# Weighted sum of the two expert outputs moved to TensorE, with output stores waited for one block later

A Trainium2 kernel in raw Bass, reviewed for correctness before it was run.

## The reference

~~~python
import math
import jax
import jax.numpy as jnp
from jax import lax
import numpy as np
D_MODEL = 1024
BATCH = 1
SEQ = 128
DEPTH = 1
DEC_BATCH = 1
DEC_SEQ = 512
PAST_LEN = 128
GRID_W = 64
RMS_EPS = 1e-6
S5_WIDTH = D_MODEL // 2
S5_GROUP = 16
S5_GROUPS = S5_WIDTH // S5_GROUP
S5_STATE = 64
HG_HEADS = 4
HG_DK = 128
HG_DV = (D_MODEL // 2) // HG_HEADS
HG_WIDTH = HG_HEADS * HG_DV
HG_KW = HG_HEADS * HG_DK
HG_CHUNK = 64
N_EXPERTS = 16
N_GROUPS = 4
EXPERTS_PER_GROUP = N_EXPERTS // N_GROUPS
TOP_K = 2
D_FF = D_MODEL
MOE_BLOCK = 128
IN_COLS = S5_WIDTH + 3 * HG_KW + 2 * HG_WIDTH + 2 * D_MODEL
IN_SPLITS = (S5_WIDTH, S5_WIDTH + HG_KW, S5_WIDTH + 2 * HG_KW, S5_WIDTH + 3 * HG_KW,
             S5_WIDTH + 3 * HG_KW + HG_WIDTH, S5_WIDTH + 3 * HG_KW + 2 * HG_WIDTH,
             S5_WIDTH + 3 * HG_KW + 2 * HG_WIDTH + D_MODEL)
kernel_name = 'hybrid_s5_hgrn2_moe_diffusion_step'
def rmsnorm(x, w):
    xf = x.astype(jnp.float32)
    y = xf * lax.rsqrt(jnp.mean(xf * xf, axis=-1, keepdims=True) + RMS_EPS)
    return y.astype(x.dtype) * w
def adaln(cvec, w_ada, b_ada):
    m = jax.nn.silu(cvec) @ w_ada + b_ada
    return jnp.split(m[:, None, :], 6, axis=-1)
def grid_pos_embed(rows, dtype):
    f32 = jnp.float32
    r = jnp.repeat(jnp.arange(rows, dtype=f32), GRID_W)
    col = jnp.tile(jnp.arange(GRID_W, dtype=f32), rows)
    quarter = D_MODEL // 4
    omega = 1.0 / (10000.0 ** (jnp.arange(quarter, dtype=f32) / quarter))
    def axis_embed(p):
        ang = p[:, None] * omega[None, :]
        return jnp.concatenate([jnp.sin(ang), jnp.cos(ang)], axis=-1)
    return jnp.concatenate([axis_embed(r), axis_embed(col)], axis=-1).astype(dtype)
def s5_scan(bu, lam_bar):
    a = jnp.broadcast_to(lam_bar, bu.shape)
    def combine(e1, e2):
        a1, b1 = e1
        a2, b2 = e2
        return a1 * a2, a2 * b1 + b2
    return lax.associative_scan(combine, (a, bu), axis=1)[1]
def s5_mixer(u, h0, lam_re, lam_im, log_step, b_re, b_im, c_re, c_im, s5_d, w_glu, b_glu):
    f32 = jnp.float32
    bsz, L, _ = u.shape
    uf = u.astype(f32).reshape(bsz, L, S5_GROUPS, S5_GROUP)
    uc = uf.astype(jnp.complex64)
    b_c = lax.complex(b_re.astype(f32), b_im.astype(f32))
    c_c = lax.complex(c_re.astype(f32), c_im.astype(f32))
    total = None
    finals = []
    for d in range(2):
        lam = lax.complex(jnp.minimum(lam_re[d].astype(f32), -1e-4), lam_im[d].astype(f32))
        step = jnp.exp(log_step[d].astype(f32))[:, None]
        lam_bar = jnp.exp(lam * step)
        b_bar = ((lam_bar - 1.0) / lam)[:, :, None] * b_c
        ud = uc if d == 0 else uc[:, ::-1]
        bu = jnp.einsum('blgc,gpc->blgp', ud, b_bar)
        if h0 is not None:
            bu = bu.at[:, 0].add(lam_bar * h0[:, d])
        st = s5_scan(bu, lam_bar)
        finals.append(st[:, -1])
        st = st if d == 0 else st[:, ::-1]
        total = st if total is None else total + st
    y = jnp.einsum('gcp,blgp->blgc', c_c, total).real + s5_d.astype(f32) * uf
    g = jax.nn.gelu(y.reshape(bsz, L, S5_WIDTH))
    out = g * jax.nn.sigmoid(g @ w_glu.astype(f32) + b_glu.astype(f32))
    return out.astype(u.dtype), jnp.stack(finals, axis=1)
def gla_chunked(q, k, v, logf, h0):
    bsz, L, H, _ = q.shape
    dv = v.shape[-1]
    n = L // HG_CHUNK
    def chunks(t):
        return t.reshape(bsz, n, HG_CHUNK, H, t.shape[-1]).transpose(1, 0, 3, 2, 4)
    tri = jnp.tril(jnp.ones((HG_CHUNK, HG_CHUNK), dtype=bool))[:, :, None]
    def step(S, blk):
        qb, kb, vb, gb = blk
        bcum = jnp.cumsum(gb, axis=2)
        rel = bcum[:, :, :, None, :] - bcum[:, :, None, :, :]
        decay = jnp.exp(jnp.where(tri, rel, -jnp.inf))
        att = jnp.einsum('bhtd,bhsd,bhtsd->bhts', qb, kb, decay)
        o = jnp.einsum('bhts,bhsv->bhtv', att, vb) + jnp.einsum('bhtd,bhdv->bhtv', qb * jnp.exp(bcum), S)
        btot = bcum[:, :, -1:]
        S = S * jnp.exp(btot[:, :, 0])[..., None] + jnp.einsum('bhsd,bhsv->bhdv', kb * jnp.exp(btot - bcum), vb)
        return S, o
    S, o = lax.scan(step, h0, (chunks(q), chunks(k), chunks(v), chunks(logf)))
    return o.transpose(1, 0, 3, 2, 4).reshape(bsz, L, H, dv), S
def hgrn2_mixer(q_in, f_fwd, f_bwd, i_in, g_out, h0, lb, norm_w):
    f32 = jnp.float32
    bsz, L, _ = q_in.shape
    q = jax.nn.silu(q_in.astype(f32).reshape(bsz, L, HG_HEADS, HG_DK)) * (HG_DK ** -0.5)
    v = i_in.astype(f32).reshape(bsz, L, HG_HEADS, HG_DV)
    total = None
    finals = []
    for d, f_raw in enumerate((f_fwd, f_bwd)):
        f = lb[d] + (1.0 - lb[d]) * jax.nn.sigmoid(f_raw.astype(f32))
        f = f.reshape(bsz, L, HG_HEADS, HG_DK)
        k, logf = 1.0 - f, jnp.log(f)
        args = (q, k, v, logf) if d == 0 else (q[:, ::-1], k[:, ::-1], v[:, ::-1], logf[:, ::-1])
        s0 = jnp.zeros((bsz, HG_HEADS, HG_DK, HG_DV), f32) if h0 is None else h0[:, d]
        o, S = gla_chunked(*args, s0)
        finals.append(S)
        o = o if d == 0 else o[:, ::-1]
        total = o if total is None else total + o
    o = total * lax.rsqrt(jnp.mean(total * total, axis=-1, keepdims=True) + RMS_EPS)
    o = o.reshape(bsz, L, HG_WIDTH) * norm_w.astype(f32) * jax.nn.silu(g_out.astype(f32))
    return o.astype(q_in.dtype), jnp.stack(finals, axis=1)
def moe_ffn(x, router_w, router_b, w_gate, w_up, w_down):
    f32 = jnp.float32
    n_tok, dm = x.shape
    scores = jax.nn.sigmoid(x.astype(f32) @ router_w.astype(f32))
    sel = (scores + router_b.astype(f32)).reshape(n_tok, N_GROUPS, EXPERTS_PER_GROUP)
    group_score = lax.top_k(sel, 2)[0].sum(-1)
    best = jnp.argmax(group_score, axis=-1)
    in_group = jnp.take_along_axis(sel, best[:, None, None], axis=1)[:, 0]
    _, local = lax.top_k(in_group, TOP_K)
    expert = best[:, None] * EXPERTS_PER_GROUP + local
    wts = jnp.take_along_axis(scores, expert, axis=1)
    wts = wts / jnp.sum(wts, axis=-1, keepdims=True)
    n_slots = n_tok * TOP_K
    flat_e = expert.reshape(-1)
    order = jnp.argsort(flat_e)
    e_sorted = flat_e[order]
    counts = jnp.zeros((N_EXPERTS,), jnp.int32).at[flat_e].add(1)
    padded = (counts + MOE_BLOCK - 1) // MOE_BLOCK * MOE_BLOCK
    pad_end = jnp.cumsum(padded)
    pad_start = pad_end - padded
    raw_start = jnp.cumsum(counts) - counts
    dest = pad_start[e_sorted] + jnp.arange(n_slots, dtype=jnp.int32) - raw_start[e_sorted]
    n_blocks = -(-n_slots // MOE_BLOCK) + N_EXPERTS
    tok = order // TOP_K
    xb = jnp.zeros((n_blocks * MOE_BLOCK, dm), x.dtype).at[dest].set(x[tok])
    blk_expert = jnp.minimum(
        jnp.searchsorted(pad_end, jnp.arange(n_blocks, dtype=jnp.int32) * MOE_BLOCK, side='right'),
        N_EXPERTS - 1)
    def expert_block(args):
        xe, e = args
        return (jax.nn.silu(xe @ w_gate[e]) * (xe @ w_up[e])) @ w_down[e]
    yb = lax.map(expert_block, (xb.reshape(n_blocks, MOE_BLOCK, dm), blk_expert)).reshape(-1, dm)
    y_slot = yb[dest] * wts.reshape(-1)[order][:, None].astype(x.dtype)
    return jax.ops.segment_sum(y_slot, tok, num_segments=n_tok)
def trunk_layer(x, cvec, s5_h0, hg_h0, lb, w_ada, b_ada, norm1_w, norm2_w, w_in,
                lam_re, lam_im, log_step, b_re, b_im, c_re, c_im, s5_d, w_glu, b_glu,
                hg_norm_w, w_br_s5, w_br_hg, w_out, router_w, router_b, w_gate, w_up, w_down):
    shift1, scale1, gate1, shift2, scale2, gate2 = adaln(cvec, w_ada, b_ada)
    h = rmsnorm(x, norm1_w) * (1.0 + scale1) + shift1
    u, q_in, f_fwd, f_bwd, i_in, g_out, gate_s5, gate_hg = jnp.split(h @ w_in, IN_SPLITS, axis=-1)
    y_s5, s5_fin = s5_mixer(u, s5_h0, lam_re, lam_im, log_step, b_re, b_im, c_re, c_im, s5_d, w_glu, b_glu)
    y_hg, hg_fin = hgrn2_mixer(q_in, f_fwd, f_bwd, i_in, g_out, hg_h0, lb, hg_norm_w)
    merged = jax.nn.sigmoid(gate_s5) * (y_s5 @ w_br_s5) + jax.nn.sigmoid(gate_hg) * (y_hg @ w_br_hg)
    x = x + gate1 * (merged @ w_out)
    h = rmsnorm(x, norm2_w) * (1.0 + scale2) + shift2
    bsz, L, _ = x.shape
    ffn = moe_ffn(h.reshape(bsz * L, D_MODEL), router_w, router_b, w_gate, w_up, w_down)
    x = x + gate2 * ffn.reshape(bsz, L, D_MODEL)
    return x, s5_fin, hg_fin
def setup_inputs(seed: int = 0) -> dict:
    key = jax.random.key(seed)
    ks = iter(jax.random.split(key, 40))
    f32 = jnp.float32
    def nrm(shape, scale):
        return scale * jax.random.normal(next(ks), shape, f32)
    G, P = S5_GROUPS, S5_STATE
    n_idx = jnp.arange(P, dtype=f32)
    return {
        'x_prompt': nrm((BATCH, SEQ, D_MODEL), 1.0),
        'x_sample': nrm((DEC_BATCH, DEC_SEQ, D_MODEL), 1.0),
        'state_s5_re': nrm((DEC_BATCH, DEPTH, 2, G, P), 0.3),
        'state_s5_im': nrm((DEC_BATCH, DEPTH, 2, G, P), 0.3),
        'state_hg': nrm((DEC_BATCH, DEPTH, 2, HG_HEADS, HG_DK, HG_DV), 0.3),
        'c': nrm((DEC_BATCH, D_MODEL), 1.0),
        'c_ctx': nrm((D_MODEL,), 1.0),
        'w_ada': nrm((DEPTH, D_MODEL, 6 * D_MODEL), 0.5 * D_MODEL ** -0.5),
        'b_ada': nrm((DEPTH, 6 * D_MODEL), 0.01),
        'norm1_w': 1.0 + nrm((DEPTH, D_MODEL), 0.01),
        'norm2_w': 1.0 + nrm((DEPTH, D_MODEL), 0.01),
        'w_in': nrm((DEPTH, D_MODEL, IN_COLS), D_MODEL ** -0.5),
        's5_lam_re': -0.5 + nrm((DEPTH, 2, G, P), 0.01),
        's5_lam_im': math.pi * n_idx + nrm((DEPTH, 2, G, P), 0.01),
        's5_log_step': jax.random.uniform(next(ks), (DEPTH, 2, G), f32, math.log(1e-3), math.log(1e-1)),
        's5_b_re': nrm((DEPTH, G, P, S5_GROUP), (2 * S5_GROUP) ** -0.5),
        's5_b_im': nrm((DEPTH, G, P, S5_GROUP), (2 * S5_GROUP) ** -0.5),
        's5_c_re': nrm((DEPTH, G, S5_GROUP, P), (2 * P) ** -0.5),
        's5_c_im': nrm((DEPTH, G, S5_GROUP, P), (2 * P) ** -0.5),
        's5_d': nrm((DEPTH, G, S5_GROUP), 0.5),
        's5_w_glu': nrm((DEPTH, S5_WIDTH, S5_WIDTH), S5_WIDTH ** -0.5),
        's5_b_glu': nrm((DEPTH, S5_WIDTH), 0.01),
        'hg_lb_logits': nrm((DEPTH, 2, HG_KW), 0.1),
        'hg_norm_w': 1.0 + nrm((DEPTH, HG_WIDTH), 0.01),
        'w_br_s5': nrm((DEPTH, S5_WIDTH, D_MODEL), S5_WIDTH ** -0.5),
        'w_br_hg': nrm((DEPTH, HG_WIDTH, D_MODEL), HG_WIDTH ** -0.5),
        'w_out': nrm((DEPTH, D_MODEL, D_MODEL), D_MODEL ** -0.5),
        'router_w': nrm((D_MODEL, N_EXPERTS), D_MODEL ** -0.5),
        'router_b': nrm((N_EXPERTS,), 0.01),
        'moe_w_gate': nrm((DEPTH, N_EXPERTS, D_MODEL, D_FF), D_MODEL ** -0.5),
        'moe_w_up': nrm((DEPTH, N_EXPERTS, D_MODEL, D_FF), D_MODEL ** -0.5),
        'moe_w_down': nrm((DEPTH, N_EXPERTS, D_FF, D_MODEL), D_FF ** -0.5),
        'norm_f_w': 1.0 + nrm((D_MODEL,), 0.01),
    }
def reference(x_prompt, x_sample, state_s5_re, state_s5_im, state_hg, c, c_ctx, w_ada, b_ada,
              norm1_w, norm2_w, w_in, s5_lam_re, s5_lam_im, s5_log_step, s5_b_re, s5_b_im,
              s5_c_re, s5_c_im, s5_d, s5_w_glu, s5_b_glu, hg_lb_logits, hg_norm_w, w_br_s5,
              w_br_hg, w_out, router_w, router_b, moe_w_gate, moe_w_up, moe_w_down, norm_f_w):
    f32 = jnp.float32
    probs = jax.nn.softmax(hg_lb_logits.astype(f32), axis=0)
    lower_bounds = jnp.cumsum(probs, axis=0) - probs[0]
    rows = x_sample.shape[1] // GRID_W
    xs = x_sample + grid_pos_embed(rows, x_sample.dtype)[None]
    xp = x_prompt
    new_s5, new_hg = [], []
    for l in range(DEPTH):
        lw = (lower_bounds[l], w_ada[l], b_ada[l], norm1_w[l], norm2_w[l], w_in[l],
              s5_lam_re[l], s5_lam_im[l], s5_log_step[l], s5_b_re[l], s5_b_im[l], s5_c_re[l], s5_c_im[l],
              s5_d[l], s5_w_glu[l], s5_b_glu[l], hg_norm_w[l], w_br_s5[l], w_br_hg[l], w_out[l],
              router_w, router_b, moe_w_gate[l], moe_w_up[l], moe_w_down[l])
        xp, s5_fin, hg_fin = trunk_layer(xp, c_ctx[None], None, None, *lw)
        new_s5.append(s5_fin)
        new_hg.append(hg_fin)
        s5_h0 = lax.complex(state_s5_re[:, l].astype(f32), state_s5_im[:, l].astype(f32))
        xs, _, _ = trunk_layer(xs, c, s5_h0, state_hg[:, l].astype(f32), *lw)
    y_prompt = rmsnorm(xp, norm_f_w)
    y_sample = rmsnorm(xs, norm_f_w)
    s5_all = jnp.stack(new_s5, axis=1)
    new_state_s5_re = s5_all.real.astype(state_s5_re.dtype)
    new_state_s5_im = s5_all.imag.astype(state_s5_im.dtype)
    new_state_hg = jnp.stack(new_hg, axis=1).astype(state_hg.dtype)
    return (y_prompt, y_sample, new_state_s5_re, new_state_s5_im, new_state_hg)
_drawn_inputs = setup_inputs
def setup_inputs(seed=0):
    import zlib
    import numpy as np
    out = dict(_drawn_inputs(seed))
    spreads = {}
    factors = {'state_s5_re': 4.221,
     'state_s5_im': 3.894,
     'state_hg': 25.378,
     'b_ada': 2.894,
     'norm1_w': 5.432,
     'norm2_w': 3.853,
     's5_lam_re': 23.486,
     's5_c_re': 4.122,
     's5_c_im': 4.676,
     's5_w_glu': 3.43,
     's5_b_glu': 8.0,
     'hg_norm_w': 8.0,
     'norm_f_w': 29.385}
    for name, (base, spread) in spreads.items():
        noise = np.random.default_rng([zlib.crc32(name.encode()), seed]).standard_normal(out[name].shape)
        drawn = base * np.exp(spread * noise) if base else spread * noise
        out[name] = jnp.asarray(drawn.astype(out[name].dtype))
    for name, factor in factors.items():
        out[name] = (out[name] * factor).astype(out[name].dtype)
    return out
~~~

## The kernel before

This version passed the check below.

Parts that the change does not touch are left out, as marked.

~~~python
import numpy as np
import concourse.bass as bass
from concourse import mybir
from contextlib import ExitStack
F32 = mybir.dt.float32
I32 = mybir.dt.int32
U8 = mybir.dt.uint8
ALU = mybir.AluOpType
ACT = mybir.ActivationFunctionType
AX = mybir.AxisListType
P = 128
D = 1024
KD = D // P
SAMPLE = 512
PROMPT = 128
TOK = SAMPLE + PROMPT
HALF = TOK // 2
CH = TOK // P
SCH = SAMPLE // P
EPS = 1e-6
BLK = 8
NB = TOK // BLK
SB = SAMPLE // BLK
PB = PROMPT // BLK
GROUPS, STATE, GC = 32, 64, 16
PAIRS = GROUPS // 2
SLOT = 2 * 2 * PAIRS
KW = (2 * BLK - 1) * GC
TWO_PI = 6.283185307179586
MAGIC = 12582912.0
HEADS = 4
LEVELS = 7
TINY = 2.0 ** -60
EXPERTS, EGROUPS, EPG = 16, 4, 4
MB = 64
OVER = (2 * TOK - EXPERTS) // MB
NBLK = EXPERTS + OVER
X_ROWS = (NBLK + 1) * MB
Y_ROWS = NBLK * MB
DFF = 1024
KF = DFF // P
T_ADA1, T_U, T_Q, T_FF, T_FB, T_V, T_ADA2, T_GLU, T_FILL, T_MERGE = 0, 16, 20, 24, 28, 32, 36, 54, 56, 74
TILES = T_MERGE + 3 * KD
RING = 6
ADA_MID = T_GLU - T_ADA2
ADA_END = 48 - 16 - ADA_MID
GRP = 4
K_STEP = 10
SMALL = {}
# ... lines 50 to 56 left out
SMALL_COLS = _at
CONST = {"ident": (0, 128), "ones": (128, 128), "before": (256, 128), "reset_f": (384, 640), "reset_b": (1024, 640),
         "lower": (1664, 16), "eps": (1680, 1), "select": (1682, 2)}
CONST_COLS = 1696
def hybrid_step(nc, x_t, x_rows, pos_rows, small, const, masks, stream, w_out, norm_f, hg_state, router_w,
                w_gate, w_up, w_down, y_rows, s5_new, hg_new):
    ctx = ExitStack()
    with ctx:
        def sem(name):
            return ctx.enter_context(nc.semaphore(name))
# ... lines 67 to 99 left out
        h_t = put("h_t", [P, KD, TOK])
        ring0 = top[0]
        ring = put("weight_ring", [P, RING, KD, P])
        qs0 = top[0]
# ... lines 104 to 146 left out
        y_hg = at("y_hg", pool0 + 20480, [P, HEADS, TOK])
        merged = at("merged", qs0, [P, KD, TOK])
        gates = at("gates", qs0 + 20480, [P, 2, 2, 2, HALF])
        mtmp = at("merge_tmp", qs0 + 30720, [P, 2, HALF])
        diag = at("row_diag", qs0 + 33280, [P, 2, 512])
        a2_row = at("scale2_row", pool0, [P, 2, D])
        b2_row = at("shift2_row", pool0 + 8192, [P, 2, D])
        wo = at("w_out_sb", pool0 + 30720, [P, KD, D])
        xp = at("x_and_pos", pool0 + 63488, [P, 2, 2, D])
        x2 = at("x2", small_end, [P, CH, D])
        g2_row = at("gate2_row", ring0, [P, 2, D])
        nf_row = at("norm_f_row", ring0 + 8192, [P, D])
        g1_row = at("gate1_row", gone, [P, 2, D])
        diag2 = at("row_diag2", ring0 + 12288, [P, 2, 512])
        h2 = at("h2", qs0 + 20480, [P, CH, D])
        h2_t = [at(f"h2_t{c}", ring0 + 12288 + 4096 * c if c < 3 else pool0 + 16384 + 4096 * (c - 3), [P, KD, P])
                for c in range(CH)]
        zero = at("zero", w0, [P, 512])
        ada_rows = at("ada_rows", end, [P, GRP * P])
        assert base + end + 2048 <= nc.sbuf_usable_end
        ada_rows1 = [at(f"ada_rows1_{i}", pool0 + 2048 * i, [P, GRP * P]) for i in range(4)]
        ada_rows2 = [at(f"ada_rows2_{i}", w0 + 2048 * i, [P, GRP * P]) for i in range(3)]
        ada_rows2 += [ada_rows, ada_rows2[0]]
        rt = at("router_tiles", gone, [P, 24, CH * EXPERTS])
        rcmp = at("router_compare", gone + 24 * 320, [P, 2, CH * EXPERTS * EPG])
        rint = at("router_ints", gone + 24 * 320 + 2560, [P, 64], I32)
        rms2 = at("row_rms", gone + 24 * 320 + 2560 + 256, [P, 8 * CH])
        rw = at("router_w_sb", gone + 24 * 320 + 2560 + 448, [P, KD, EXPERTS])
        assert gone + 24 * 320 + 2560 + 448 + 512 <= small_end
        w_slot = [at(f"expert_w{s}", end - (s + 1) * 4096, [P, KD, P]) for s in range(3 * KF)]
        x_blk = at("x_block", qs0, [P, D])
        x_blk_t = at("x_block_t", qs0 + 4096, [P, KD, MB])
        act_t = at("act_t", qs0 + 8192, [P, KF, MB])
        y_blk = at("y_block", qs0 + 12288, [P, 512])
        silu = at("silu_tmp", qs0 + 16384, [P, 2, MB])
        got = [at(f"gathered{i}", pool0 + i * 4096, [P, D]) for i in range(2 * CH)]
        fin = [at(f"final{i}", pool0 + (10 + i) * 4096, [P, D]) for i in range(CH)]
        fsq = at("final_sq", pool0 + 15 * 4096, [P, D])
        ps = ctx.enter_context(nc.psum_tensor("ps", [P, 8, 512], F32))
        def pair(job):
            n = job % 3
            return ps[:, 2 * n:2 * n + 2, 0:HALF]
        def pair_flat(job):
            n = job % 3
            return ps[:, 2 * n:2 * n + 2, :]
        def bank(job):
            return ps[:, 6 + job % 2, :]
        u_dram = nc.dram_tensor("u_scratch", [4, P, BLK, NB], F32, kind="Internal").ap()
        g_dram = nc.dram_tensor("g_scratch", [GROUPS, GC, BLK, NB], F32, kind="Internal").ap()
        x_sorted = nc.dram_tensor("x_sorted", [X_ROWS, D], F32, kind="Internal").ap()
        y_sorted = nc.dram_tensor("y_sorted", [Y_ROWS, D], F32, kind="Internal").ap()
# ... lines 198 to 223 left out
        u_loaded = sem("u_loaded")
        zeroed = sem("zeroed")
        for_act = sem("for_act")
        m_ready = sem("m_ready")
        kc_ready = sem("kc_ready")
        w_loaded = sem("w_loaded")
        scan_done = sem("scan_done")
        g_stored = sem("g_stored")
        g_loaded = sem("g_loaded")
        y_s5_ready = sem("y_s5_ready")
        hg0_in = sem("hg0_in")
        states_ready = sem("states_ready")
        rw_in = sem("rw_in")
        x_blk_in = sem("x_blk_in")
        y_copied = sem("y_copied")
        y_free = sem("y_free")
        xt_done = sem("xt_done")
        y_stored = sem("y_stored")
        blocks_done = sem("blocks_done")
        got_in = [sem(f"got_in{s}") for s in range(CH)]
        c_ready = sem("c_ready")
        step_ready = sem("step_ready")
        lb_sub = sem("lb_sub")
        lb_exp = sem("lb_exp")
        x_ready = sem("x_ready")
        sq_ready = sem("sq_ready")
        angle_ready = sem("angle_ready")
        sin_ready = sem("sin_ready")
        f_pos = sem("f_pos")
        f_log = sem("f_log")
        glu_used = sem("glu_used")
        b_ready = sem("b_ready")
        dec_ready = sem("dec_ready")
        e_sub = sem("e_sub")
        e_exp = sem("e_exp")
        for_dve = sem("for_dve")
        node_ready = sem("node_ready")
        dve_took = sem("dve_took")
        osq_ready = sem("osq_ready")
# ... lines 263 to 265 left out
        silu_ready = sem("silu_ready")
        x3_ready = sem("x3_ready")
        fss_sum = sem("fss_sum")
        fss_ready = sem("fss_ready")
# ... lines 270 to 287 left out
        A = {}
# ... lines 289 to 293 left out
        V = {}
# ... lines 295 to 304 left out
        def bc(ap, axis, m):
            shape = list(ap.shape)
            return ap.unsqueeze(axis).broadcast_to(tuple(shape[:axis] + [m] + shape[axis:]))
        ident, ones = con("ident"), con("ones")
        TOTAL, DEST = NBLK, NBLK + 1
        START = DEST + 2 * CH
        IN_MERGE = 12
# ... lines 312 to 318 left out
        STEPS = [(d, l) for d in range(2) for l in range(LEVELS)]
# ... lines 320 to 332 left out
        def _(sp):
# ... lines 334 to 377 left out
                    sp.dma_start(w_slot[3 * f + 1][:, :, :], w_up[bass.ds(e, 1), f, :, :, :]
                                 .rearrange("a p k c -> p (a k) c")).then_inc(gu_in[f], 16)
                    sp.wait_ge(down_done, b * KF + (f + 1))
                    sp.dma_start(w_slot[3 * f + 2][:, :, :], w_down[bass.ds(e, 1), f, :, :, :]
                                 .rearrange("a p k c -> p (a k) c")).then_inc(dn_in[f], 16)
            for c in range(CH):
                sp.wait_ge(fin_ready, c + 1)
                sp.dma_start(y_rows[c, :, :], fin[c][:, :]).then_inc(out_done, 16)
            sp.wait_ge(out_done, 16 * CH)
            sp.wait_ge(s5_out, 16)
        def dest(c, j):
            return rint[:, DEST + CH * j + c:DEST + 1 + CH * j + c]
        def toeplitz(eng, which, loaded):
            for s in which:
                lo = (BLK - 1 - s) * GC
                for r in range(4):
                    eng.dma_start(wt[s * GC:(s + 1) * GC, r, :, :],
                                  kc[r * 32:r * 32 + GC, :, lo:lo + P]).then_inc(loaded, 16)
        ZEROED = 16 * (X_ROWS // P + (OVER * MB + P - 1) // P)
        @block.gpsimd
        def _(pool):
            steps = [0]
            def done(ins):
                steps[0] += 1
                ins.then_inc(pool_step, 1)
                pool.wait_ge(pool_step, steps[0])
            pool.wait_ge(masks_in, 16)
            nc.gpsimd.tensor_copy(mask[:, :, :], mask_f[:, :, :]).then_inc(mask_ready, 1)
            pool.wait_ge(mask_ready, 1)
            pool.wait_ge(act_took, A["u"] + 4)
            pool.dma_start(u_dram.rearrange("m p s b -> p m (s b)"),
                           u_perm[:, :, :, :].rearrange("p m s b -> p m (s b)")).then_inc(u_stored, 16)
            pool.wait_ge(u_stored, 16)
            u_src = u_dram.rearrange("m p s b -> (m p) s b").rearrange("(g c) s b -> s c g b", c=GC)
            for s in range(BLK):
                pool.dma_start(uf[s * GC:(s + 1) * GC, :, :], u_src[s, :, :, :]).then_inc(u_loaded, 16)
            done(nc.gpsimd.memset(zero[:, :], 0.0))
            for r in range(0, X_ROWS, P):
                pool.dma_start(x_sorted[r:r + P, :].rearrange("r (h d) -> r h d", h=2), bc(zero[:, :], 1, 2))\
                    .then_inc(zeroed, 16)
            for r in range(EXPERTS * MB, Y_ROWS, P):
                n = min(P, Y_ROWS - r)
                pool.dma_start(y_sorted[r:r + n, :].rearrange("r (h d) -> r h d", h=2), bc(zero[0:n, :], 1, 2))\
                    .then_inc(zeroed, 16)
            pool.wait_ge(zeroed, ZEROED)
            pool.wait_ge(kc_ready, 1)
            toeplitz(pool, range(BLK), w_loaded)
            pool.wait_ge(scan_done, 1)
            pool.dma_start(s5_new, xh[:, NB, :]).then_inc(s5_out, 16)
            pool.wait_ge(act_took, A["y"] + 4)
            g_dst = g_dram.rearrange("g c t b -> t c g b")
            for t8 in range(BLK):
                pool.dma_start(g_dst[t8, :, :, :], yg[t8 * GC:(t8 + 1) * GC, :, :]).then_inc(g_stored, 16)
            pool.wait_ge(g_stored, 16 * BLK)
            pool.dma_start(g_t[:, :, :], g_dram.rearrange("g c t b -> (g c) (t b)")
                           .rearrange("(m p) n -> p m n", p=P)).then_inc(g_loaded, 16)
            pool.wait_ge(y_s5_ready, 1)
            pool.dma_start(st[:, 0, 0, :, :], hg_state[0, :, :, :].rearrange("h d v -> d h v")).then_inc(hg0_in, 16)
            pool.dma_start(st[:, 1, SCH - 1, :, :], hg_state[1, :, :, :].rearrange("h d v -> d h v"))\
                .then_inc(hg0_in, 16)
            pool.wait_ge(states_ready, 1)
            for d in range(2):
                pool.dma_start(hg_new[d, :, :, :].rearrange("h d v -> d h v"), st[:, d, SCH, :, :])\
                    .then_inc(hg_out, 16)
            pool.dma_start(rw[:, :, :], router_w).then_inc(rw_in, 16)
            pool.wait_ge(zeroed, ZEROED)
            pool.wait_ge(dest_ready, 1)
            pool.wait_ge(h2_ready, CH)
            for c in range(CH):
                for j in range(2):
                    pool.indirect_dma_start(out=x_sorted, out_offset=bass.IndirectOffsetOnAxis(ap=dest(c, j), axis=0),
                                            in_=h2[:, c, :], in_offset=None).then_inc(x_scattered, 16)
            pool.wait_ge(x_scattered, 16 * 2 * CH)
            pool.wait_ge(route_ready, 1)
            pool.dma_start(x_blk[0:MB, :], x_sorted[0:MB, :]).then_inc(x_blk_in, 16)
            pool.sem_inc(y_copied, 1)
            pool.sem_inc(y_free, 1)
            blocks = pool.value_load(rint[0:1, TOTAL:TOTAL + 1], min_val=EXPERTS, max_val=NBLK)
            with pool.Fori(0, NBLK) as i:
                with pool.If(i < blocks):
                    pool.wait_ge(xt_done, i + 1)
                    pool.dma_start(x_blk[0:MB, :], x_sorted[bass.ds(i * MB + MB, MB), :]).then_inc(x_blk_in, 16)
                    pool.wait_ge(y_copied, i + 2)
                    for half in range(2):
                        pool.dma_start(y_sorted[bass.ds(i * MB, MB), 512 * half:512 * half + 512],
                                       y_blk[MB * half:MB * half + MB, :]).then_inc(y_stored, 16)
                    pool.wait_ge(y_stored, i * 32 + 32)
                    pool.sem_inc(y_free, 1)
                pool.nop()
            pool.wait_ge(x_blk_in, blocks * 16 + 16)
            pool.sem_inc(blocks_done, 1)
            pool.wait_ge(blocks_done, 1)
            for c in range(CH):
                for j in range(2):
                    pool.indirect_dma_start(out=got[2 * c + j][:, :], out_offset=None, in_=y_sorted,
                                            in_offset=bass.IndirectOffsetOnAxis(ap=dest(c, j), axis=0))\
                        .then_inc(got_in[c], 16)
        @block.scalar
        def _(act):
            eps = con("eps")
            act.wait_ge(small_in, 16)
            act.wait_ge(c_zeroed, 1)
            nc.scalar.activation(csil[:, :, 0:2], par("cvec").rearrange("p (k v) -> p k v", v=2), ACT.Silu)\
                .then_inc(c_ready, 1)
            nc.scalar.activation(lt[:, 2, :], par("log_step"), ACT.Exp).then_inc(step_ready, 1)
            act.wait_ge(lb_sub, 1)
            nc.scalar.activation(lb[:, :], lb[:, :], ACT.Exp).then_inc(lb_exp, 1)
            def take(job, out, func, src=None, **kw):
                act.wait_ge(for_act, job + 1)
                nc.scalar.activation(out, pair(job) if src is None else src, func, **kw).then_inc(act_took, 1)
            def take_rows(job, out, count):
                take(job, out[:, 0:count * P], ACT.Copy, pair_flat(job)[:, 0, 0:count * P])
# ... lines 490 to 501 left out
            for k in range(KD):
                act.wait_ge(xs_ready, k + 1)
                for cv, (lo, hi) in enumerate(((0, SAMPLE), (SAMPLE, TOK))):
                    last = nc.scalar.activation(h_t[:, k, lo:hi], x_tt[:, k, lo:hi], ACT.Identity,
                                                bias=mod[:, k, cv:cv + 1])
                last.then_inc(h_ready, 1)
            def halves(ap):
# ... lines 509 to 517 left out
            for n in range(8):
                d, ri, half = n // 4, n // 2 % 2, n % 2
                job = A["gt"] + n
                take(job, gt[:, d, ri, 8 * half:8 * half + 8, :].rearrange("p (a i) c -> p a (i c)", a=2), ACT.Copy,
                     pair_flat(job))
            for n in range(8):
                d, ri, half = n // 4, n // 2 % 2, n % 2
                job = A["x"] + n
                c0 = d * 32 + ri * PAIRS + 8 * half
                src = pair(job).rearrange("p a (i b) -> p a i b", b=NB)
                act.wait_ge(for_act, job + 1)
# ... lines 529 to 642 left out
            with act.Fori(0, NBLK) as i:
                with act.If(i < blocks):
                    for f in range(KF):
                        act.wait_ge(gu_done, i * KF + f + 1)
                        nc.scalar.activation(silu[:, f % 2, :], ps[:, f % 2, 0:MB], ACT.Silu).then_inc(silu_ready, 1)
                    act.wait_ge(xt_done, i + 2)
                    copy_x()
                act.nop()
            for c in range(CH):
                act.wait_ge(x3_ready, c + 1)
                nc.scalar.activation(fsq[:, :], fin[c][:, :], ACT.Square, accum_out=rms2[:, 16 + c:17 + c])\
                    .then_inc(fss_sum, 1)
# ... lines 655 to 658 left out
        def _(dve):
# ... lines 660 to 680 left out
            def norm2(c):
# ... lines 682 to 684 left out
                done(vec.scalar_tensor_tensor(h2[:, c, :], x2[:, c, :], rms2[:, 8 + c:9 + c], a2_row[:, cv, :],
                                                    ALU.mult, ALU.mult))
                vec.tensor_tensor(h2[:, c, :], h2[:, c, :], b2_row[:, cv, :], ALU.add).then_inc(h2_ready, 1)
            def final(c):
                dve.wait_ge(fss_ready, c + 1)
# ... lines 690 to 866 left out
            for d in range(2):
                f_all, k_all = (ff, kf) if d == 0 else (fb, kb)
                note(vec.tensor_scalar(k_all[:, :, :], f_all[:, :, :], -1.0, 1.0, ALU.mult, ALU.add))
                done(vec.tensor_scalar(ex[:, :, :], f_all[:, :, :], TINY, 1.0 / TINY, ALU.min, ALU.mult))
                vec.tensor_scalar(f_all[:, :, :], f_all[:, :, :], TINY, None, ALU.max).then_inc(f_pos, 1)
                dve.wait_ge(f_log, d + 1)
                done(vec.tensor_tensor(f_all[:, :, :], f_all[:, :, :], ex[:, :, :], ALU.add))
# ... lines 874 to 997 left out
            ROWS = ((g1_row, mod[:, 16:24, :]), (a2_row, scale2[:, :, :]), (b2_row, mod[:, 24:32, :]),
# ... lines 999 to 1025 left out
            for c in range(CH):
                cv = 0 if c < SCH else 1
                dve.wait_ge(xp_in[c % 2], 32 * (c // 2) + (32 if c < SCH else 16))
                if c < SCH:
                    done(vec.tensor_tensor(xp[:, c % 2, 0, :], xp[:, c % 2, 0, :], xp[:, c % 2, 1, :], ALU.add))
                for half in range(2):
                    job = V["wo"] + 2 * c + half
                    cols = slice(512 * half, 512 * half + 512)
                    dve.wait_ge(for_dve, job + 1)
                    took(vec.tensor_tensor(x2[:, c, cols], bank(job), g1_row[:, cv, cols], ALU.mult), job)
                vec.tensor_tensor(x2[:, c, :], x2[:, c, :], xp[:, c % 2, 0, :], ALU.add).then_inc(x2_ready, 1)
                norm2(c)
            def tile3(n, m=EXPERTS):
                return rt[:, n, 0:CH * m].rearrange("p (c e) -> p c e", c=CH)
            N_SC, N_SEL, N_RANK, N_GS, N_GR, N_M, N_W, N_D5, N_POS, N_CAR, N_CNT, N_OV, N_INC, N_OB, N_START, \
                N_AFTER, N_ROW, N_T1, N_T2, N_A, N_B = range(21)
            cmp1 = rcmp[:, 0, :].rearrange("p (g j k) -> p g j k", j=EPG, k=EPG)
# ... lines 1043 to 1056 left out
            ranks(rt[:, N_RANK, :].rearrange("p (g j) -> p g j", j=EPG), sel, CH * EGROUPS)
            done(vec.tensor_scalar(rt[:, N_RANK, :], rt[:, N_RANK, :], 1.5, None, ALU.is_lt))
            done(vec.tensor_tensor(rt[:, N_T1, :], rt[:, N_SEL, :], rt[:, N_RANK, :], ALU.mult))
            done(vec.tensor_reduce(rt[:, N_GS, 0:20], rt[:, N_T1, :].rearrange("p (g j) -> p g j", j=EPG), AX.X, ALU.add))
            ranks(rt[:, N_GR, 0:20].rearrange("p (g j) -> p g j", j=EGROUPS),
                  rt[:, N_GS, 0:20].rearrange("p (g j) -> p g j", j=EGROUPS), CH)
            done(vec.tensor_scalar(rt[:, N_GR, 0:20], rt[:, N_GR, 0:20], 0.5, None, ALU.is_lt))
            vec.tensor_tensor(rt[:, N_M, :].rearrange("p (g j) -> p g j", j=EPG),
                              rt[:, N_RANK, :].rearrange("p (g j) -> p g j", j=EPG), bc(rt[:, N_GR, 0:20], 2, EPG),
# ... lines 1066 to 1085 left out
            cnt, ov, inc, ob, start, after = (rt[:, n, 0:16] for n in (N_CNT, N_OV, N_INC, N_OB, N_START, N_AFTER))
            more = TOK // MB - 1
            over = rcmp[:, 0, 0:EXPERTS * more].rearrange("p (e j) -> p e j", e=EXPERTS)
            done(vec.tensor_scalar(ov, cnt, 1.0 / MB, None, ALU.mult))
            done(vec.tensor_tensor(over, bc(ov, 2, more), bc(par("count")[:, 1:1 + more], 1, EXPERTS), ALU.is_gt))
            done(vec.tensor_reduce(ov, over, AX.X, ALU.add))
# ... lines 1092 to 1094 left out
            done(vec.tensor_tensor(after, inc, par("count")[:, 1:EXPERTS + 1], ALU.add))
            done(vec.scalar_tensor_tensor(tile3(N_ROW), bc(start, 1, CH), float(MB), tile3(N_POS), ALU.mult, ALU.add))
            big = float(1 << 20)
            done(vec.tensor_scalar(rt[:, N_T1, :], rt[:, N_M, :], -big, big, ALU.mult, ALU.add))
# ... lines 1099 to 1102 left out
            for j, n in enumerate((N_A, N_B)):
                done(vec.tensor_tensor(tile3(n), tile3(n), bc(rt[:, N_D5, 5 * j:5 * j + 5], 2, EXPERTS), ALU.is_equal))
                done(vec.tensor_tensor(rt[:, n, :], rt[:, n, :], rt[:, N_W, :], ALU.mult))
                done(vec.tensor_reduce(rt[:, N_GS, 20 + 5 * j:25 + 5 * j], tile3(n), AX.X, ALU.add))
            vec.tensor_copy(rint[:, DEST:DEST + 2 * CH], rt[:, N_D5, 0:10]).then_inc(dest_ready, 1)
            own = bc(par("count")[:, 0:NBLK], 2, EXPERTS)
            r1 = rcmp[:, :, :].rearrange("p a n -> p (a n)")[:, 0:NBLK * EXPERTS].rearrange("p (j e) -> p j e", j=NBLK)
            done(vec.tensor_tensor(r1, own, bc(after, 1, NBLK), ALU.is_ge))
            done(vec.tensor_reduce(rt[:, N_T1, 0:NBLK], r1, AX.X, ALU.add))
            note(vec.tensor_copy(rint[:, 0:NBLK], rt[:, N_T1, 0:NBLK]))
            note(vec.tensor_copy(rint[:, TOTAL:TOTAL + 1], after[:, EXPERTS - 1:EXPERTS]))
            done(vec.tensor_scalar(rint[:, START:START + EXPERTS], start, -1.0, None, ALU.add))
            vec.nop().then_inc(route_ready, 1)
            make_diag(IN_MERGE)
            for n in range(IN_MERGE, 16):
                if n + 1 < 16:
                    make_diag(n + 1)
                take_row(n)
            blocks = dve.value_load(rint[0:1, TOTAL:TOTAL + 1], min_val=EXPERTS, max_val=NBLK)
            with dve.Fori(0, NBLK) as i:
                with dve.If(i < blocks):
                    for f in range(KF):
                        dve.wait_ge(silu_ready, i * KF + f + 1)
                        vec.tensor_tensor(act_t[:, f, :], silu[:, f % 2, :], ps[:, 2 + f % 2, 0:MB], ALU.mult)\
                            .then_inc(prod_ready, 1)
                    dve.wait_ge(down_done, i * KF + KF)
                    dve.wait_ge(y_free, i + 1)
                    vec.tensor_copy(y_blk[:, :], ps[:, 4, :]).then_inc(y_copied, 1)
                dve.nop()
            w_of = rt[:, N_GS, 20:30]
            for c in range(CH):
                cv = 0 if c < SCH else 1
                dve.wait_ge(got_in[c], 32)
                done(vec.tensor_scalar(got[2 * c][:, :], got[2 * c][:, :], w_of[:, c:c + 1], None, ALU.mult))
                done(vec.scalar_tensor_tensor(got[2 * c][:, :], got[2 * c + 1][:, :], w_of[:, 5 + c:6 + c],
                                              got[2 * c][:, :], ALU.mult, ALU.add))
                done(vec.tensor_tensor(got[2 * c][:, :], got[2 * c][:, :], g2_row[:, cv, :], ALU.mult))
                vec.tensor_tensor(fin[c][:, :], got[2 * c][:, :], x2[:, c, :], ALU.add).then_inc(x3_ready, 1)
                if c >= 1:
                    final(c - 1)
            final(CH - 1)
        @block.tensor
        def _(pe):
            mm = nc.tensor.matmul
            def act_bank(job):
                if job >= 3:
                    pe.wait_ge(act_took, job - 2)
            def dve_bank(job):
                if job >= 2:
                    pe.wait_ge(dve_took, job - 1)
            owed = [0]
            def free_tiles(n=1):
                owed[0] += n
            def first(ins):
                if owed[0]:
                    ins.then_inc(tile_used, owed[0])
# ... lines 1159 to 1162 left out
            def project(job, t, used=1, by_row=False):
                act_bank(job)
                w = tile(t)
                for k in range(KD):
                    if by_row:
                        pe.wait_ge(h_ready, k + 1)
                    for a in range(2):
                        last = mm(pair(job)[:, a, :], w[:, k, :], h_t[:, k, a * HALF:(a + 1) * HALF],
                                  start=(k == 0), stop=(k == KD - 1))
                        if k == 0 and a == 0:
# ... lines 1173 to 1175 left out
            def half_project(job, t, a):
                act_bank(job)
                w = tile(t)
                for k in range(KD):
                    last = mm(pair(job)[:, a, :], w[:, k, :], h_t[:, k, a * HALF:(a + 1) * HALF], start=(k == 0),
                              stop=(k == KD - 1))
                    if k == 0:
# ... lines 1183 to 1186 left out
            def ada(job, t0, count):
                act_bank(job)
                for j in range(count):
                    w = tile(t0 + j)
                    for k in range(KD):
                        rows = slice(32 * (k % 4), 32 * (k % 4) + 32)
                        last = mm(pair_flat(job)[rows, 0, j * P:(j + 1) * P], csil[:, k, :], w[:, k, :],
                                  start=(k < 4), stop=(k >= 4))
                        if k == 0:
# ... lines 1196 to 1198 left out
            def select(job, raw, rows, j0, count):
                pe.wait_ge(act_took, raw + 1)
                for j in range(count):
                    last = mm(bank(job)[:, 2 * (j0 + j):2 * (j0 + j) + 2], rows[:, j * P:(j + 1) * P],
                              con("select"), start=True, stop=True)
                return last
# ... lines 1205 to 1216 left out
            for k in range(KD):
                for a in range(2):
                    last = mm(pair(A["ss1"])[:, a, :], ones, x_sq[:, k, a * HALF:(a + 1) * HALF], start=(k == 0),
                              stop=(k == KD - 1))
                    if k == 0 and a == 0:
# ... lines 1222 to 1232 left out
            for n in range(8):
                d, ri, half = n // 4, n // 2 % 2, n % 2
                job = A["gt"] + n
                pe.wait_ge(gpre_ready, d + 1)
# ... lines 1237 to 1409 left out
            def spread(n):
                job = row_job(n)
                pe.wait_ge(row_diag, n + 1)
                dve_bank(job)
                mm(bank(job), ones, (diag if n < IN_MERGE else diag2)[:, n % 2, :], start=True, stop=True).then_inc(for_dve, 1)
            pe.wait_ge(y_s5_ready, 1)
            for m in range(KD):
                for w in range(2):
# ... lines 1418 to 1422 left out
                    for a in range(2):
                        job = br_job(2 * m + w, a)
                        dve_bank(job)
                        for k in range(4):
                            last = mm(bank(job)[:, 0:HALF], br[:, 4 * w + k, :], y[:, k, a * HALF:(a + 1) * HALF],
                                      start=(k == 0), stop=(k == 3))
                            if k == 0:
# ... lines 1430 to 1436 left out
            def turn_h2(c):
# ... lines 1438 to 1440 left out
                for k in range(KD):
                    last = nc.tensor.transpose(pair_flat(job)[:, k // 4, (k % 4) * P:(k % 4 + 1) * P],
                                               h2[:, c, k * P:(k + 1) * P], ident)
                last.then_inc(for_act, 1)
            def logits(c):
# ... lines 1446 to 1448 left out
                for k in range(KD):
                    last = mm(pair_flat(job)[:, 0, 0:EXPERTS], h2_t[c][:, k, :], rw[:, k, :], start=(k == 0),
                              stop=(k == KD - 1))
                last.then_inc(for_act, 1)
# ... lines 1453 to 1455 left out
            for c in range(CH):
                for half in range(2):
                    job = V["wo"] + 2 * c + half
                    dve_bank(job)
                    for k in range(KD):
                        last = mm(bank(job), merged[:, k, c * P:(c + 1) * P], wo[:, k, 512 * half:512 * half + 512],
                                  start=(k == 0), stop=(k == KD - 1))
                    last.then_inc(for_dve, 1)
# ... lines 1464 to 1477 left out
            dve_bank(job)
            mm(bank(job)[:, 0:80], con("before"), rt[:, 5, :], start=True, stop=True)
            mm(bank(job)[:, 80:160], ones, rt[:, 5, :], start=True, stop=True).then_inc(for_dve, 1)
            for n in range(IN_MERGE, 16):
                spread(n)
            pe.wait_ge(route_ready, 1)
            pe.wait_ge(dve_took, row_job(15) + 1)
            blocks = pe.value_load(rint[0:1, TOTAL:TOTAL + 1], min_val=EXPERTS, max_val=NBLK)
            def transpose_x():
                for k in range(KD):
                    last = nc.tensor.transpose(ps[:, 6, k * MB:(k + 1) * MB], x_blk[0:MB, k * P:(k + 1) * P],
                                               ident[0:MB, 0:MB])
                last.then_inc(xt_done, 1)
            pe.wait_ge(x_blk_in, 16)
            transpose_x()
            with pe.Fori(0, NBLK) as i:
                with pe.If(i < blocks):
                    e = pe.value_load(rint[0:1, bass.ds(i, 1)], min_val=0, max_val=EXPERTS - 1)
                    pe.wait_ge(xt_copied, i + 1)
                    def down(f):
                        pe.wait_ge(prod_ready, i * KF + f + 1)
                        pe.wait_ge(dn_in[f], e * 16 + 16)
                        if f == 0:
                            pe.wait_ge(y_copied, i + 1)
                        for half in range(2):
                            last = mm(ps[MB * half:MB * half + MB, 4, :], act_t[:, f, :],
                                      w_slot[3 * f + 2][:, 4 * half:4 * half + 4, :].rearrange("p k c -> p (k c)"),
                                      start=(f == 0), stop=(f == KF - 1))
                        last.then_inc(down_done, 1)
                    for f in range(KF):
                        pe.wait_ge(gu_in[f], e * 32 + 32)
                        if f >= 2:
                            pe.wait_ge(prod_ready, i * KF + f - 1)
                        if f == KF - 1:
                            pe.wait_ge(x_blk_in, i * 16 + 32)
                        for w in range(2):
                            for k in range(KD):
                                for g in range(2):
                                    cols = slice(64 * g, 64 * g + 64)
                                    last = mm(ps[cols, 2 * w + f % 2, 0:MB], w_slot[3 * f + w][:, k, cols],
                                              x_blk_t[:, k, :], start=(k == 0), stop=(k == KD - 1))
                        last.then_inc(gu_done, 1)
                        if f == KF - 1:
                            transpose_x()
                        if f >= 1:
                            down(f - 1)
                    down(KF - 1)
                pe.nop()
def _tiles(w, n):
    k = w.shape[0] // P
    return w.reshape(k, P, n, P).transpose(2, 1, 0, 3)
def _constants():
    cst = np.zeros((P, CONST_COLS), np.float32)
    cst[:, 0:128] = np.eye(P)
    cst[:, 128:256] = 1.0
    cst[:, 256:384] = np.triu(np.ones((P, P)), 1)
    t = np.arange(TOK)
    cst[:, 384:1024] = (t % P != 0)
    cst[:, 1024:1664] = (t % P != P - 1)
    cst[:, 1664:1680] = np.tril(np.ones((EPG, EPG)), -1).reshape(-1)
    cst[:, 1680] = EPS
    for v in range(2):
        cst[v::32, 1682 + v] = 1.0
    masks = np.zeros((P, 2 * LEVELS, P), np.float32)
    s, t = np.arange(P)[:, None], np.arange(P)[None, :]
    for l in range(LEVELS):
        half = (P // 2) >> l
        left = (s // (2 * half) == t // (2 * half)) & (s // half % 2 == 0) & (t // half % 2 == 1)
        masks[:, l] = left
        masks[:, LEVELS + l] = left.T
    return cst, masks
def _positions():
# ... lines 1550 to 1552 left out
    def embed(n):
        ang = np.arange(n, dtype=np.float32)[:, None] * omega[None, :].astype(np.float32)
        return np.concatenate([np.sin(ang), np.cos(ang)], axis=-1).astype(np.float32)
    row, col = embed(SAMPLE // grid_w), embed(grid_w)
    full = np.concatenate([np.repeat(row, grid_w, axis=0), np.tile(col, (SAMPLE // grid_w, 1))], axis=-1)
    return row, col, full
def kernel(**inputs):
# ... lines 1560 to 1574 left out
    fill("lam_im", by_state(a["s5_lam_im"][0]))
    fill("log_step", by_state(np.broadcast_to(a["s5_log_step"][0][:, :, None], (2, GROUPS, STATE))))
    fill("b_re", by_pair(a["s5_b_re"][0]))
    fill("b_im", by_pair(a["s5_b_im"][0]))
# ... lines 1579 to 1593 left out
    fill("s5_d", sd.reshape(P, 8))
    fill("router_b", a["router_b"][None, :])
    fill("pos_row", row.T.reshape(4, P, 8).transpose(1, 0, 2).reshape(P, 32))
    fill("pos_col", col.T.reshape(4, P, 64).transpose(1, 0, 2).reshape(P, 256))
    fill("id16", np.tile(np.concatenate([np.eye(GC), np.zeros((GC, GC))]), (4, 1)))
    fill("count", np.arange(48)[None, :])
    ada = _tiles(a["w_ada"][0], 48)
    w_in = _tiles(a["w_in"][0], 40)
# ... lines 1602 to 1628 left out
    for name, x in ins.items():
        x = np.ascontiguousarray(x)
        arrays["in_" + name] = x
        args.append(nc.dram_tensor("in_" + name, x.shape, mybir.dt.from_np(x.dtype), kind="ExternalInput").ap())
    for name, shape in outs.items():
        args.append(nc.dram_tensor("out_" + name, shape, F32, kind="ExternalOutput").ap())
# ... lines 1635 to 1642 left out
~~~

## The change

The change takes the routing-weighted sum of each token's two expert rows off VectorE. A diagonal matrix is built per token chunk and choice, and TensorE accumulates the two products in PSUM, so VectorE only applies the gate and adds the residual. In the expert loop, the wait for a block's output store moves to the next trip, so the store overlaps the next block's work. Two of the DMAs that zero `y_sorted` now count on `y_stored`, which starts that semaphore at 32 and makes one wait formula serve every trip.

~~~diff
--- before.py
+++ after.py
@@ -161,8 +161,9 @@
         h2 = at("h2", qs0 + 20480, [P, CH, D])
         h2_t = [at(f"h2_t{c}", ring0 + 12288 + 4096 * c if c < 3 else pool0 + 16384 + 4096 * (c - 3), [P, KD, P])
                 for c in range(CH)]
         zero = at("zero", w0, [P, 512])
+        w_diag = at("weight_diag", ring0 + 16384, [P, 2 * CH, P])
         ada_rows = at("ada_rows", end, [P, GRP * P])
         assert base + end + 2048 <= nc.sbuf_usable_end
         ada_rows1 = [at(f"ada_rows1_{i}", pool0 + 2048 * i, [P, GRP * P]) for i in range(4)]
         ada_rows2 = [at(f"ada_rows2_{i}", w0 + 2048 * i, [P, GRP * P]) for i in range(3)]
@@ -240,8 +241,11 @@
         xt_done = sem("xt_done")
         y_stored = sem("y_stored")
         blocks_done = sem("blocks_done")
         got_in = [sem(f"got_in{s}") for s in range(CH)]
+        w_diag_ready = sem("w_diag_ready")
+        summed = sem("summed")
+        sum_took = sem("sum_took")
         c_ready = sem("c_ready")
         step_ready = sem("step_ready")
         lb_sub = sem("lb_sub")
         lb_exp = sem("lb_exp")
@@ -392,9 +396,9 @@
                 lo = (BLK - 1 - s) * GC
                 for r in range(4):
                     eng.dma_start(wt[s * GC:(s + 1) * GC, r, :, :],
                                   kc[r * 32:r * 32 + GC, :, lo:lo + P]).then_inc(loaded, 16)
-        ZEROED = 16 * (X_ROWS // P + (OVER * MB + P - 1) // P)
+        ZEROED = 16 * (X_ROWS // P + (OVER * MB + P - 1) // P - 2)
         @block.gpsimd
         def _(pool):
             steps = [0]
             def done(ins):
@@ -417,9 +421,9 @@
                     .then_inc(zeroed, 16)
             for r in range(EXPERTS * MB, Y_ROWS, P):
                 n = min(P, Y_ROWS - r)
                 pool.dma_start(y_sorted[r:r + n, :].rearrange("r (h d) -> r h d", h=2), bc(zero[0:n, :], 1, 2))\
-                    .then_inc(zeroed, 16)
+                    .then_inc(zeroed if r < Y_ROWS - 2 * P else y_stored, 16)
             pool.wait_ge(zeroed, ZEROED)
             pool.wait_ge(kc_ready, 1)
             toeplitz(pool, range(BLK), w_loaded)
             pool.wait_ge(scan_done, 1)
@@ -450,22 +454,22 @@
             pool.wait_ge(x_scattered, 16 * 2 * CH)
             pool.wait_ge(route_ready, 1)
             pool.dma_start(x_blk[0:MB, :], x_sorted[0:MB, :]).then_inc(x_blk_in, 16)
             pool.sem_inc(y_copied, 1)
-            pool.sem_inc(y_free, 1)
             blocks = pool.value_load(rint[0:1, TOTAL:TOTAL + 1], min_val=EXPERTS, max_val=NBLK)
             with pool.Fori(0, NBLK) as i:
                 with pool.If(i < blocks):
                     pool.wait_ge(xt_done, i + 1)
                     pool.dma_start(x_blk[0:MB, :], x_sorted[bass.ds(i * MB + MB, MB), :]).then_inc(x_blk_in, 16)
+                    pool.wait_ge(y_stored, i * 32 + 32)
+                    pool.sem_inc(y_free, 1)
                     pool.wait_ge(y_copied, i + 2)
                     for half in range(2):
                         pool.dma_start(y_sorted[bass.ds(i * MB, MB), 512 * half:512 * half + 512],
                                        y_blk[MB * half:MB * half + MB, :]).then_inc(y_stored, 16)
-                    pool.wait_ge(y_stored, i * 32 + 32)
-                    pool.sem_inc(y_free, 1)
                 pool.nop()
             pool.wait_ge(x_blk_in, blocks * 16 + 16)
+            pool.wait_ge(y_stored, blocks * 32 + 32)
             pool.sem_inc(blocks_done, 1)
             pool.wait_ge(blocks_done, 1)
             for c in range(CH):
                 for j in range(2):
@@ -1117,8 +1121,10 @@
             for n in range(IN_MERGE, 16):
                 if n + 1 < 16:
                     make_diag(n + 1)
                 take_row(n)
+            vec.tensor_tensor(w_diag[:, :, :], bc(ident, 1, 2 * CH), bc(rt[:, N_GS, 20:30], 2, P), ALU.mult)\
+                .then_inc(w_diag_ready, 1)
             blocks = dve.value_load(rint[0:1, TOTAL:TOTAL + 1], min_val=EXPERTS, max_val=NBLK)
             with dve.Fori(0, NBLK) as i:
                 with dve.If(i < blocks):
                     for f in range(KF):
@@ -1128,17 +1134,15 @@
                     dve.wait_ge(down_done, i * KF + KF)
                     dve.wait_ge(y_free, i + 1)
                     vec.tensor_copy(y_blk[:, :], ps[:, 4, :]).then_inc(y_copied, 1)
                 dve.nop()
-            w_of = rt[:, N_GS, 20:30]
             for c in range(CH):
                 cv = 0 if c < SCH else 1
-                dve.wait_ge(got_in[c], 32)
-                done(vec.tensor_scalar(got[2 * c][:, :], got[2 * c][:, :], w_of[:, c:c + 1], None, ALU.mult))
-                done(vec.scalar_tensor_tensor(got[2 * c][:, :], got[2 * c + 1][:, :], w_of[:, 5 + c:6 + c],
-                                              got[2 * c][:, :], ALU.mult, ALU.add))
-                done(vec.tensor_tensor(got[2 * c][:, :], got[2 * c][:, :], g2_row[:, cv, :], ALU.mult))
-                vec.tensor_tensor(fin[c][:, :], got[2 * c][:, :], x2[:, c, :], ALU.add).then_inc(x3_ready, 1)
+                dve.wait_ge(summed, c + 1)
+                vec.tensor_tensor(fin[c][:, :].rearrange("p (a n) -> p a n", a=2), ps[:, 2 * (c % 2):2 * (c % 2) + 2, :],
+                                  g2_row[:, cv, :].rearrange("p (a n) -> p a n", a=2), ALU.mult).then_inc(sum_took, 1)
+                dve.wait_ge(sum_took, c + 1)
+                vec.tensor_tensor(fin[c][:, :], fin[c][:, :], x2[:, c, :], ALU.add).then_inc(x3_ready, 1)
                 if c >= 1:
                     final(c - 1)
             final(CH - 1)
         @block.tensor
@@ -1522,8 +1526,18 @@
                         if f >= 1:
                             down(f - 1)
                     down(KF - 1)
                 pe.nop()
+            pe.wait_ge(w_diag_ready, 1)
+            for c in range(CH):
+                pe.wait_ge(got_in[c], 32)
+                if c >= 2:
+                    pe.wait_ge(sum_took, c - 1)
+                for half in range(2):
+                    for j in range(2):
+                        last = mm(ps[:, 2 * (c % 2) + half, :], w_diag[:, CH * j + c, :],
+                                  got[2 * c + j][:, 512 * half:512 * half + 512], start=(j == 0), stop=(j == 1))
+                last.then_inc(summed, 1)
 def _tiles(w, n):
     k = w.shape[0] // P
     return w.reshape(k, P, n, P).transpose(2, 1, 0, 3)
 def _constants():
~~~

## The check

The check is the build for the chip, then a run in the instruction-level simulator with its race detector on. The run must end, and the outputs must be finite and agree with the reference within bounds. The ways it can end:

A. it passes
B. a data race: two accesses to the same memory (SBUF, PSUM or DRAM) that nothing orders, a PSUM bank conflict among them
C. a semaphore race: a wait that different increments can meet, or an increment or clear that is not ordered with a wait and can change what the wait sees
D. deadlock or hang: instructions wait on each other for ever, whether the build finds the cycle, the simulator stops, or the run times out
E. NaN or inf turns up in an output or on the way
F. wrong values: finite, but they differ from the reference by more than the check allows
G. a read of memory that was never written or still holds another tile's data, or an access out of bounds
H. the build refuses the kernel: no space, an operand or instruction that the hardware rules do not allow, or a check of the builder such as low-precision accumulation
I. the chip stops the program with an error

## The review, before the run

**Counts.** `OVER` = 1264 // 64 = 19, so `NBLK` = 35, `X_ROWS` = 2304 and `Y_ROWS` = 2240.
- Zeroing `x_sorted` takes 18 DMAs. Zeroing `y_sorted` takes 10, at r = 1024 to 2176.
- `r < Y_ROWS - 2 * P` means r < 1984, so 8 count on `zeroed` and r = 2048 and 2176 count on `y_stored`. `ZEROED` is 16 × 26, which matches.
- At trip i, `y_stored` has been promised 32 + 32i and the wait is `i * 32 + 32`. It therefore asks for everything issued, and no partial mix can meet it. The last wait, `blocks * 32 + 32`, is also the full total.

**Loop hand-over.** On trip i, Pool raises `y_free` to i+1, DVE copies and raises `y_copied` to i+2, and Pool then stores. No cycle appears. `y_blk` is overwritten only after the previous store was waited for. The gathers from `y_sorted` follow the full wait, so they see every store and both late zero fills.

**PSUM.** The sums use banks `2 * (c % 2) + half`, that is 0 to 3, which held gate and up. PE's last `down` waited for all of `prod_ready`. That covers DVE's reads and, through `silu_ready`, ACT's reads. Reuse at c = 2, 3, 4 waits for `sum_took` of 1, 2, 3, which is the right predecessor each time. Each output is 512 fp32, one bank.

**`w_diag`.** It covers `ring0` + 16384 to 21504. It clears `diag2`, which ends at 16384, and overlaps `h2_t[1]` and `h2_t[2]`. Those were read by the logits matmuls, and the routing DVE has finished depends on them. Index `CH * j + c` matches columns 20 to 29 of `N_GS`. The matmul gives w[p] · got[p, n]. The products with zero are harmless because the gathered rows are finite.

**`got` and `fin`.** The gathers start after `blocks_done`, which follows the last `down`, so no expert weight is still being read. DVE waits for `sum_took` before it reads `fin` back.

**The `zero` buffer: least trust.** All 28 zeroing DMAs read the 2 KiB at `w0`. Before, `pool.wait_ge(zeroed, ZEROED)` ahead of `toeplitz` covered every one of those reads. Now it covers 26. The last two are first waited for in the expert loop, by `pool.wait_ge(y_stored, i * 32 + 32)`.

The same bytes are reused long before that. `ada_rows2` starts with `at("ada_rows2_0", w0, …)`, exactly the 2048 bytes of `zero`, and ACT writes it during the second adaLN pass. The name `w0` and the wait's position also suggest that `wt`, filled by `toeplitz`, lies there, though its declaration is not shown.

One route from the zeroing DMAs to ACT ran through Pool's `zeroed` wait, then `w_loaded`, PE and `for_act`. The two moved DMAs are no longer on it. For the Toeplitz loads themselves, sitting ahead of them on Pool's queue is no substitute: the Trainium skill's DMA page says completion semaphores are the ordering an author has. In simulated time the reads very likely finish before the overwrite, so values would stay right. A detector that follows semaphores should still report a write against a pending DMA read.

What could save it is a detector that treats one queue's DMAs as ordered.

**Other risks.** The [P, 2, 512] operands have matching shapes, and DVE takes only one PSUM input. Three more semaphores are unlikely to exhaust the 256 on the core, of which some are reserved.

Chances: A 0.27, B 0.61, C 0.04, D 0.02, E 0.01, F 0.02, G 0.01, H 0.02, I 0.00.

Forecast: B.

## The result

The version failed with a data race.

~~~text
RaceCondition: Single-core race (core 0)
WRITE(toeplitz_79) without proper synchronization with prior op READ(zero_125) that updates y_stored to 16, but this WRITE only waited on y_stored >= 0. Both are SDMA packets (numbered per (queue, engine) ring, over the whole run, in the order their producers registered them): prior is packets on SWDGE queue 0 (qPoolDynamic) engines 0,1,2,3,4,5,6,7,8,9,10,11,12,13,14,15 (#35 on engine 0); current is packets on SWDGE queue 0 (qPoolDynamic) engines 0,1,2,3,4,5,6,7,8,9,10,11,12,13,14,15 (#37 on engine 0): the two DMAs spray these bytes over their engines differently (or the simulator does not kno [cut]
Prior Instruction I-480 :  PL DMACopy out=[dt.float32@y_sorted_set+2097152:[[512, 256], [1, 1], [1, 512]]] in=[dt.float32@zero_125_set:[[512, 128], [0, 2], [1, 512]]] queue=qPoolDynamic mode=Copy oob_is_err=True cce_op=AluOpType.bypass single_packet=False ant_dge_precooked=False  update:S[y_stored]+=16
Current Instruction I-484 :  PL DMACopy wait:S[kc_ready]>=1 out=[dt.float32@toeplitz_79_set:[[4096, 16], [128, 8], [1, 128]]] in=[dt.float32@kernels_88_set+112:[[1920, 16], [240, 8], [1, 128]]] queue=qPoolDynamic mode=Copy oob_is_err=True cce_op=AluOpType.bypass single_packet=False ant_dge_precooked=False  update:S[w_loaded]+=16
~~~

## The repair

A later version passed the same check. Against the failing version:

~~~diff
--- before.py
+++ after.py
@@ -418,18 +418,19 @@
             done(nc.gpsimd.memset(zero[:, :], 0.0))
             for r in range(0, X_ROWS, P):
                 pool.dma_start(x_sorted[r:r + P, :].rearrange("r (h d) -> r h d", h=2), bc(zero[:, :], 1, 2))\
                     .then_inc(zeroed, 16)
             for r in range(EXPERTS * MB, Y_ROWS, P):
                 n = min(P, Y_ROWS - r)
                 pool.dma_start(y_sorted[r:r + n, :].rearrange("r (h d) -> r h d", h=2), bc(zero[0:n, :], 1, 2))\
                     .then_inc(zeroed if r < Y_ROWS - 2 * P else y_stored, 16)
             pool.wait_ge(zeroed, ZEROED)
+            pool.wait_ge(y_stored, 32)
             pool.wait_ge(kc_ready, 1)
             toeplitz(pool, range(BLK), w_loaded)
             pool.wait_ge(scan_done, 1)
             pool.dma_start(s5_new, xh[:, NB, :]).then_inc(s5_out, 16)
             pool.wait_ge(act_took, A["y"] + 4)
             g_dst = g_dram.rearrange("g c t b -> t c g b")
             for t8 in range(BLK):
                 pool.dma_start(g_dst[t8, :, :, :], yg[t8 * GC:(t8 + 1) * GC, :, :]).then_inc(g_stored, 16)
             pool.wait_ge(g_stored, 16 * BLK)
~~~

## Why

**The fault.** The change takes two DMAs out of a completion count that also protected their source buffer. All 28 zeroing DMAs read the tile `zero`, placed at `w0`. The increments are now split by `.then_inc(zeroed if r < Y_ROWS - 2 * P else y_stored, 16)`. With `Y_ROWS` = 2240 the test is r < 1984, so the DMAs at r = 2048 and r = 2176 count on `y_stored`. To match, `ZEROED` gained `- 2` and fell from 16 × 28 = 448 to 16 × 26 = 416.

**What follows on Pool's queue.** The next lines are `pool.wait_ge(zeroed, ZEROED)`, `pool.wait_ge(kc_ready, 1)` and `toeplitz(pool, range(BLK), w_loaded)`. Before the change, the first wait proved that every read of `zero` had ended. After it, the wait proves that for 26 DMAs. The other two are first waited for in the expert loop, by `pool.wait_ge(y_stored, i * 32 + 32)`, long after the Toeplitz loads are issued.

**The message.**
- The prior instruction writes `y_sorted` at offset 2097152. That is 2048 × 1024, so it is the DMA at r = 2048, the first of the two that were moved. It reads 128 partitions of `zero_125` and raises `y_stored` to 16.
- The current instruction writes `toeplitz_79` from `kernels_88_set+112`. The code has `lo = (BLK - 1 - s) * GC`, and 7 × 16 = 112, so this is s = 0. The offset contains no partition step, so r = 0. It is the first Toeplitz load.
- That load carries only the wait for `kc_ready`, and no earlier wait on Pool's queue names `y_stored`. Hence "this WRITE only waited on y_stored >= 0".

Both DMAs are on one Pool queue, and the tool still refuses to treat them as ordered. Its stated reason is that they spray the bytes over their engines differently, or that the simulator does not know something; the line is cut there. One covers 128 partitions and the other 16, so a partition may be read by one engine and written by another.

The message also confirms that `toeplitz_79` shares bytes with `zero`.

**The repair.** Its only line is `pool.wait_ge(y_stored, 32)`, placed before `kc_ready` and the Toeplitz loads. At that point only the two moved DMAs have touched `y_stored`, 16 each, so 32 is their full total. Passing it means both have completed and so have read `zero`. This is a cure: it restores, for all 28 DMAs, the ordering that the earlier version had. The later waits on `y_stored` keep their arithmetic, because the line adds no increment. Trip 0's wait for 32 is simply already met.

**What has nothing to do with it.** The repaired version differs in that one line and passes the same check. The diagonal matmuls, banks 0 to 3, `w_diag`, `summed`, `sum_took` and the delayed store wait therefore stand as written.

**Not settled.** The message names one pair. Whether the DMA at r = 2176, or ACT's later write of `ada_rows2[0]` over the same bytes, would also have been reported in the failing version is not shown. Nor is it shown whether the Toeplitz load overlapped the read in simulated time.

## On a chip

The hazard is real on a chip: the Trainium skill's page "DMA: Bandwidth & Descriptors" says that nothing orders DMAs across the 16 engines, so a Toeplitz row could land in `zero` before a late zeroing DMA has read it and be copied into `y_sorted` rows from 2048 on. No chip run is shown. Whether such a row would reach an output depends on which rows the gathers name and which of those rows the expert loop's stores overwrite first, and part of that routing code is left out.

## The review in hindsight

The review was right. The deciding step was to treat the moved DMAs as readers of `zero` as well as writers of `y_sorted`: "Before, `pool.wait_ge(zeroed, ZEROED)` ahead of `toeplitz` covered every one of those reads. Now it covers 26." Working out that r = 2048 and 2176 are the two affected DMAs named the instruction the tool later printed.

It gave more weight to ACT's `ada_rows2[0]`, whose address is visible, than to the Toeplitz loads, and a Toeplitz load was in the pair reported. With the declaration of `wt` left out, that emphasis is fair, and the review did name `wt` as the likely tenant of those bytes.

The one escape it left open was "a detector that treats one queue's DMAs as ordered". The tool's wording shows that a shared queue did not suffice here; the reason it gives is that the two transfers spread the bytes over their engines differently, or an alternative that the cut line does not finish. The partition counts in the code, 128 against 16, already differed.

## What to carry to other kernels

When a DMA's completion is moved to another semaphore or waited for later, list both ends of the transfer. The destination may not be needed until much later, while the source buffer is reused soon, and the old wait may have been its only guard. Lowering a wait's total can mean that some transfer has lost that guard, so find the next writer of its source bytes and the next user of its destination. Issuing two DMAs on the same queue does not replace the wait when they spray the shared bytes over their engines differently.
